# A change to a kernel

A Trainium2 kernel in raw Bass. Each change is traced through the code before it is run; then its result is given, and at the end why.

## The inputs

From the reference program:

~~~python
D_MODEL = 1024
BATCH = 1
SEQ = 128
DEPTH = 1
DEC_BATCH = 1
DEC_SEQ = 2048
PAST_LEN = 128
GRID_W = 64
MIX_W = D_MODEL
ATT_W = MIX_W // 2
RET_W = MIX_W - ATT_W
HEAD_DIM = 64
N_Q_HEADS = ATT_W // HEAD_DIM
N_KV_HEADS = 2
Q_PER_KV = N_Q_HEADS // N_KV_HEADS
KV_W = N_KV_HEADS * HEAD_DIM
N_RET_HEADS = 4
RET_DV = RET_W // N_RET_HEADS
RET_DK = RET_DV // 2
RET_QK_W = N_RET_HEADS * RET_DK
ROPE_THETA = 10000.0
Q_BLOCK = 128
RET_CHUNK = 128
N_EXPERTS = 16
EXPERT_FF = 1024
CAPACITY_FACTOR = 2
EPS = 1e-6
IN_COLS = ATT_W + 2 * KV_W + 2 * RET_QK_W + 2 * RET_W
SPLIT_POINTS = (ATT_W, ATT_W + KV_W, ATT_W + 2 * KV_W, ATT_W + 2 * KV_W + RET_QK_W,
                ATT_W + 2 * KV_W + 2 * RET_QK_W, ATT_W + 2 * KV_W + 2 * RET_QK_W + RET_W)
kernel_name = 'hymba_dit_retention_ec_step'
_drawn_inputs = setup_inputs
def setup_inputs(seed: int = 0) -> dict:
    key = jax.random.key(seed)
    ks = jax.random.split(key, 24)
    f32 = jnp.float32
    def nrm(k, shape, scale):
        return jax.random.normal(k, shape, f32) * scale
    base_decay = np.log(-np.log(1.0 - 2.0 ** (-5.0 - np.arange(N_RET_HEADS)))).astype(np.float32)
    return {
        'x_prompt': nrm(ks[0], (BATCH, SEQ, D_MODEL), 1.0),
        'x_sample': nrm(ks[1], (DEC_BATCH, DEC_SEQ, D_MODEL), 1.0),
        'cache_attn_k': nrm(ks[2], (DEC_BATCH, DEPTH, PAST_LEN, N_KV_HEADS, HEAD_DIM), 1.0),
        'cache_attn_v': nrm(ks[3], (DEC_BATCH, DEPTH, PAST_LEN, N_KV_HEADS, HEAD_DIM), 1.0),
        'state_ret': nrm(ks[4], (DEC_BATCH, DEPTH, 2, N_RET_HEADS, RET_DK, RET_DV), 0.5),
        'c': nrm(ks[5], (DEC_BATCH, D_MODEL), 1.0),
        'c_ctx': nrm(ks[6], (D_MODEL,), 1.0),
        'w_mod': nrm(ks[7], (DEPTH, D_MODEL, 6 * D_MODEL), D_MODEL ** -0.5),
        'b_mod': nrm(ks[8], (DEPTH, 6 * D_MODEL), 0.02),
        'norm1_w': 1.0 + nrm(ks[9], (DEPTH, D_MODEL), 0.02),
        'norm2_w': 1.0 + nrm(ks[10], (DEPTH, D_MODEL), 0.02),
        'w_in': nrm(ks[11], (DEPTH, D_MODEL, IN_COLS), D_MODEL ** -0.5),
        'q_norm_w': 1.0 + nrm(ks[12], (DEPTH, HEAD_DIM), 0.02),
        'k_norm_w': 1.0 + nrm(ks[13], (DEPTH, HEAD_DIM), 0.02),
        'ret_decay_logit': jnp.asarray(base_decay)[None, None, :] + nrm(ks[14], (DEPTH, 2, N_RET_HEADS), 0.1),
        'ret_gn_w': 1.0 + nrm(ks[15], (DEPTH, N_RET_HEADS, RET_DV), 0.02),
        'w_out': nrm(ks[16], (DEPTH, MIX_W, D_MODEL), MIX_W ** -0.5),
        'w_router': nrm(ks[17], (DEPTH, D_MODEL, N_EXPERTS), D_MODEL ** -0.5),
        'w_gate': nrm(ks[18], (DEPTH, N_EXPERTS, D_MODEL, EXPERT_FF), D_MODEL ** -0.5),
        'w_up': nrm(ks[19], (DEPTH, N_EXPERTS, D_MODEL, EXPERT_FF), D_MODEL ** -0.5),
        'w_down': nrm(ks[20], (DEPTH, N_EXPERTS, EXPERT_FF, D_MODEL), EXPERT_FF ** -0.5),
        'norm_f_w': 1.0 + nrm(ks[21], (D_MODEL,), 0.02),
    }
def setup_inputs(seed=0):
    import zlib
    import numpy as np
    out = dict(_drawn_inputs(seed))
    spreads = {}
    factors = {'cache_attn_k': 4.216,
     'cache_attn_v': 4.998,
     'state_ret': 3.215,
     'q_norm_w': 5.374,
     'k_norm_w': 8.168,
     'ret_gn_w': 12.875,
     'norm_f_w': 7.618,
     'norm2_w': 4.208}
    for name, (base, spread) in spreads.items():
        noise = np.random.default_rng([zlib.crc32(name.encode()), seed]).standard_normal(out[name].shape)
        drawn = base * np.exp(spread * noise) if base else spread * noise
        out[name] = __import__('jax').numpy.asarray(drawn.astype(out[name].dtype))
    for name, factor in factors.items():
        out[name] = (out[name] * factor).astype(out[name].dtype)
    return out
~~~

## The kernel

This version passes the check below. Parts that the changes do not touch are left out, as marked.

~~~python
from contextlib import ExitStack
import concourse.bass as bass
from concourse import mybir
P = 128
D = 1024
DC = D // P
T_LAT = 2048
NT = T_LAT // P
T_CTX = 128
NTA = NT + 1
GRID_W = 64
HD = 64
NQ = 8
NKV = 2
QPK = NQ // NKV
NH = NQ + NKV
ATT_W = NQ * HD
KV_W = NKV * HD
RH = 4
DK = 64
DV = 128
RQK = RH * DK
RET_W = RH * DV
IN_COLS = ATT_W + 2 * KV_W + 2 * RQK + 2 * RET_W
QK_W = ATT_W + KV_W
REST_W = IN_COLS - QK_W
NE = 16
FF = 1024
FC = FF // P
CAP = 2 * T_LAT // NE
CAP_CTX = 2 * T_CTX // NE
SLOTS = CAP + CAP_CTX
EPS = 1e-6
# ... lines 34 to 43 left out
SHIFT1, SCALE1, GATE1, SHIFT2, SCALE2, GATE2 = (n * DC for n in range(6))
LAT, CTX = 0, 1
EARLY = GATE1
NORM1, NORM2, COND, GROUPN, NV = 6 * DC, 7 * DC, 8 * DC, 10 * DC, 10 * DC + RH
def lane(count, parity, ahead=0):
    return count + (parity + ahead) // 2, (parity + ahead) % 2
class Core:
    def __init__(self, nc, ctx):
        self.nc, self.ctx = nc, ctx
        self.own = []
    def sb(self, name, shape, dt=F32):
        return self.ctx.enter_context(self.nc.sbuf_tensor(name, shape, dt))
    def ps(self, name, shape, dt=F32):
        return self.ctx.enter_context(self.nc.psum_tensor(name, shape, dt))
    def sem(self, name):
        self.own.append(self.ctx.enter_context(self.nc.semaphore(name)))
        return self.own[-1]
    def clear(self):
        with self.nc.Block() as block:
            @block.sync
            def _(sp):
                for sem in self.own:
                    self.nc.sync.sem_clear(sem)
    def sems(self, name, n):
        return [self.sem(f"{name}_{i}") for i in range(n)]
def three_pass(nc, out, w_hi, w_lo, x_hi, x_lo, first, last):
# ... lines 70 to 230 stand in the diff
        ev = k.sems("p_ev", 5)
        q_sq, q_ss, q_ms, q_rs = k.sem("p_q_sq"), k.sem("p_q_ss"), k.sem("p_q_ms"), k.sem("p_q_rs")
        q_n, q_w, q_cos, q_sin, q_rot = (k.sem(f"p_q_{n}") for n in ("n", "w", "cos", "sin", "rot"))
        qk_out, rest_out, ctx_out = k.sem("p_qk_out"), k.sem("p_rest_out"), k.sem("p_ctx_out")
        x_v = a["x_sample"][0].rearrange("(h j p) d -> h j p d", j=2, p=P)
        rope_v = a["rope"].rearrange("(h j p) c f -> h j p c f", j=2, p=P)
# ... lines 237 to 239 left out
        blocks = ctx.enter_context(ExitStack())
        block = blocks.enter_context(nc.Block())
        LOOP = NT // 2 - 2
        def tile_of(v, h, j):
            if isinstance(h, int):
                return v[h, j]
            w = v[bass.ds(h, 1), j]
            return w.rearrange("a p n -> (a p) n") if len(w.shape) == 3 else w.rearrange("a p c f -> (a p) c f")
        def over_tiles(eng, body):
            for i in range(2):
                body(i // 2, i % 2, i)
            with eng.Fori(1, LOOP + 1) as h:
# ... lines 252 to 254 left out
                body(i // 2, i % 2, i)
        def is_ctx(i):
# ... lines 257 to 276 stand in the diff
                    sp.dma_start(s["q"][NT], qk[:, 0:NQ, :].rearrange("p h f -> p (h f)")).then_inc(qk_out, 16)
                    sp.dma_start(s["kv"][NT + 1, :, 0:KV_W], qk[:, NQ:NH, :].rearrange("p h f -> p (h f)"))\
                      .then_inc(qk_out, 16)
                    sp.dma_start(a["new_attn_k"][0, 0].rearrange("t h f -> t (h f)"),
                                 qk[:, NQ:NH, :].rearrange("p h f -> p (h f)")).then_inc(ctx_out, 16)
                else:
                    sp.wait_ge(q_rot, i + 1)
                    sp.dma_start(tile_of(q_v, h, j), qk[:, 0:NQ, :].rearrange("p h f -> p (h f)")).then_inc(qk_out, 16)
                    sp.dma_start(tile_of(kv_v, h, j)[:, 0:KV_W], qk[:, NQ:NH, :].rearrange("p h f -> p (h f)"))\
# ... lines 286 to 288 left out
                if is_ctx(i):
                    sp.dma_start(s["kv"][NT + 1, :, KV_W:], pr[:, QK_W:QK_W + KV_W]).then_inc(rest_out, 16)
                    sp.dma_start(s["ret"][NT], pr[:, QK_W + KV_W:]).then_inc(rest_out, 16)
                    sp.dma_start(a["new_attn_v"][0, 0].rearrange("t h f -> t (h f)"), pr[:, QK_W:QK_W + KV_W])\
                      .then_inc(ctx_out, 16)
# ... lines 294 to 299 stand in the diff
            sp.dma_start(s["kv"][NT, :, KV_W:], a["cache_attn_v"][0, 0].rearrange("t h f -> t (h f)"))\
              .then_inc(ctx_out, 16)
            sp.wait_ge(qk_out, 32 * NTA)
            sp.wait_ge(rest_out, 32 * NTA)
            sp.wait_ge(ctx_out, 64)
        @block.tensor
# ... lines 306 to 312 stand in the diff
                        t.then_inc(turned, 1)
            def groups(h, j, i, which):
                for n in which:
                    at, w = GROUPS[n]
                    pe.wait_ge(ev[n], i)
                    if n == 0:
                        pe.wait_ge(hi_ok, i + 1)
                        pe.wait_ge(lo_ok, i + 1)
                    for c in range(DC):
# ... lines 322 to 351 stand in the diff
                at, w = GROUPS[n]
# ... lines 353 to 365 stand in the diff
            over_tiles(act, body)
        @block.vector
# ... lines 368 to 374 stand in the diff
            def split(h, j, i):
                dve.wait_ge(hi_ok, i + 1)
                nc.vector.tensor_tensor(h_lo[j][:, :, :], hT[:, :, :], h_hi[j][:, :, :].bitcast(F32), ALU.subtract)\
                    .then_inc(lo_ok, 1)
            def leave(h, j, i, n):
                at, w = GROUPS[n]
# ... lines 381 to 389 stand in the diff
                nc.vector.reduce_sum(hss[:, :], t1[:, :, :], AX).then_inc(q_ss, 1)
                dve.wait_ge(q_ss, i + 1)
                dve.wait_ge(q_rs, i)
                nc.vector.tensor_scalar(hms[:, :], hss[:, :], 1.0 / HD, EPS, ALU.mult, ALU.add).then_inc(q_ms, 1)
                if not is_ctx(i):
                    dve.wait_ge(q_w, i + 1)
                    dve.wait_ge(rope_in[j], (h + 1) * 16)
                    nc.vector.tensor_tensor(t1[:, :, :], qk[:, :, :], rope[j][:, 0:1, :].broadcast_to([P, NH, HD]),
                                            ALU.mult).then_inc(q_cos, 1)
                leave(h, j, i, 2)
                if not is_ctx(i):
# ... lines 401 to 415 stand in the diff
                    root(i + 1)
# ... lines 417 to 419 left out
                v = pr[:, 0:QK_W].rearrange("p (h f) -> p h f", f=HD)
                nc.gpsimd.tensor_tensor(t1[:, :, :], v, v, ALU.mult).then_inc(q_sq, 1)
                pool.wait_ge(q_ms, i + 1)
                nc.gpsimd.tensor_tensor(hrs[:, :], hms[:, :], half[:, :], ALU.pow).then_inc(q_rs, 1)
                pool.wait_ge(q_rs, i + 1)
                pool.wait_ge(qk_out, i * 32)
                nc.gpsimd.tensor_tensor(qk[:, :, :], v, hrs[:, :].rearrange("p (h o) -> p h o", o=1)
                                        .broadcast_to([P, NH, HD]), ALU.mult).then_inc(q_n, 1)
                pool.wait_ge(q_n, i + 1)
                nc.gpsimd.tensor_tensor(qk[:, :, :], qk[:, :, :], qk_w[:, :, :], ALU.mult).then_inc(q_w, 1)
                if not is_ctx(i):
                    pool.wait_ge(q_w, i + 1)
                    for half_at in range(2):
                        dst = t2[:, :, :].rearrange("p h (r x f) -> p h r x f", r=2, x=2)
                        src = qk[:, :, :].rearrange("p h (r x f) -> p h r x f", r=2, x=2)
                        tab = rope[j][:, 1, :].rearrange("p (r x f) -> p r x f", r=2, x=2)
                        for r in range(2):
                            ins = nc.gpsimd.tensor_tensor(
                                dst[:, :, r, half_at, :], src[:, :, r, 1 - half_at, :],
                                tab[:, r:r + 1, half_at, :].broadcast_to([P, NH, HD // 4]), ALU.mult)
                        ins.then_inc(q_sin, 1)
            over_tiles(pool, body)
        blocks.close()
        k.clear()
# ... lines 444 to 459 left out
def retention(nc, g, a, s):
    with ExitStack() as ctx:
# ... lines 462 to 472 left out
        half = k.sb("r_half", [P, RH])
# ... lines 474 to 505 left out
        y_ok, c_t, c_ok = (k.sem(f"r_{n}") for n in ("y_ok", "c_t", "c_ok"))
        c_out = k.sems("r_c_out", 2)
        blocks = ctx.enter_context(ExitStack())
        block = blocks.enter_context(nc.Block())
# ... lines 510 to 545 left out
            def load(q, j):
                i = QUAD * q + j
                if not (isinstance(i, int) and i < QUAD):
                    sp.wait_ge(kfb_ok, i - (QUAD - 1))
                src = s["ret"][i] if isinstance(i, int) else s["ret"][bass.ds(i, 1)].rearrange("a p n -> (a p) n")
                sp.dma_start(k_row[j][:, :], src[:, K0:V0]).then_inc(kv_in[j], 16)
                sp.dma_start(at_tile(vals, i, slice(None)), src[:, V0:G0]).then_inc(kv_in[j], 16)
# ... lines 553 to 794 left out
                    ins = nc.tensor.transpose(ps_a[:, c, :], qk_row[j][:, c * P:(c + 1) * P], g["ident"][:, :])
# ... lines 796 to 800 left out
                    ins = nc.tensor.transpose(ps_b[:, c, :], qfb[j][:, c, :, :].rearrange("p d f -> p (d f)"), g["ident"][:, :])
# ... lines 802 to 843 left out
                    ins = nc.tensor.transpose(ps_c[:, c, :], y[:, c * P:(c + 1) * P], g["ident"][:, :])
# ... lines 845 to 860 left out
KEY_TILES = NT + 1
BANK_W = [448, 448, 448, 448, KEY_TILES * P - 4 * 448]
# ... lines 863 to 874 left out
def attention(nc, g, a, s):
    with ExitStack() as ctx:
        k = Core(nc, ctx)
        NK = NTA + 1
        scale = HD ** -0.5
# ... lines 880 to 897 left out
        HALF = P // 2
        wm = [k.sb(f"a_wm{i}", [P, DC, w]) for i, w in enumerate((P, HALF))]
# ... lines 900 to 912 left out
        wm_in, gain_ok, whole = k.sems("a_wm_in", 2), k.sem("a_gain_ok"), k.sem("a_whole")
# ... lines 914 to 916 left out
        wmod_v = [a["w_mod"][0].rearrange("(k p) (e n) -> e p k n", p=P, n=w) for w in (P, HALF)]
        blocks = ctx.enter_context(ExitStack())
        block = blocks.enter_context(nc.Block())
# ... lines 920 to 962 left out
            def __init__(self, i):
                self.n, self.more = {-1: (0, 0), 0: (2, 0)}.get(i if isinstance(i, int) else 1,
                                                                (2 + USES0, (i - 1) * (USES // 2)))
# ... lines 966 to 1030 left out
        def _(pool):
            nc.gpsimd.memset(fold[:, :], 0.0).then_inc(fold_ok, 1)
            for half_at in range(2):
                pool.wait_ge(fold_ok, half_at + 1)
                nc.gpsimd.affine_select(out=fold[:, :], in_=fold[:, :], compare_op=ALU.not_equal, fill=1.0,
                                        base=-half_at * HD, pattern=[[-1, HD]], channel_multiplier=1).then_inc(fold_ok, 1)
# ... lines 1037 to 1080 left out
            def turn(i, h, n, bank):
                b, before = bank.next()
                pe.wait_ge(emptied[b], before)
                if n == turns_of(i)[0]:
                    pe.wait_ge(exped[segs_of(i)[-1]], i * NQ + h + 1)
                for c in range(4 * n, min(4 * n + 4, KEY_TILES)):
                    ins = nc.tensor.transpose(ps_t[b][:, c % 4, :], prob[h % 2][:, c * P:(c + 1) * P], g["ident"][:, :])
                ins.then_inc(filled[b], 1)
# ... lines 1089 to 1114 left out
            def modulation(i, n, bank):
                b, before = bank.next()
                pe.wait_ge(wm_in[n], (i + 1) * 16)
                pe.wait_ge(emptied[b], before)
                for c in range(DC):
                    ins = nc.tensor.matmul(ps_t[b][0:(P, HALF)[n], 0, 0:2], wm[n][:, c, :], g["cc"][:, c, :],
                                           start=(c == 0), stop=(c == DC - 1))
                ins.then_inc(filled[b], 1)
# ... lines 1123 to 1318 left out
                nc.vector.tensor_tensor(scale, scale, g["cols"][:, SCALE2:SCALE2 + DC].rearrange("p (e o) -> p e o", o=1)
                                        .broadcast_to([P, DC, 2]), ALU.add).then_inc(whole, 1)
                dve.wait_ge(whole, 3)
                nc.vector.tensor_scalar(g["gain"][:, 1, :, :], g["mod"][:, SCALE2:SCALE2 + DC, :], 1.0, None, ALU.add)\
                    .then_inc(gain_ok, 1)
                dve.wait_ge(gain_ok, 1)
                nc.vector.tensor_tensor(g["gain"][:, 1, :, :], g["gain"][:, 1, :, :],
                                        g["cols"][:, NORM2:NORM2 + DC].rearrange("p (e o) -> p e o", o=1)
                                        .broadcast_to([P, DC, 2]), ALU.mult).then_inc(gain_ok, 1)
# ... lines 1328 to 1363 left out
        w_hi, w_lo = k.sb("o_w_hi", [P, DC, D], F32R), k.sb("o_w_lo", [P, DC, D], F32R)
        raw = g["w_out"]
# ... lines 1366 to 1372 left out
        xn = [k.sb(f"o_xn{i}", [P, D]) for i in range(2)]
        hT = k.sb("o_hT", [P, DC, P])
        junk = k.sb("o_junk", [P, D], BF16)
        ss, ms, rs, half = (k.sb(f"o_{n}", [P, 1]) for n in ("ss", "ms", "rs", "half"))
# ... lines 1377 to 1381 left out
        raw_in, wm_in = g["w_out_in"], g["gate2_in"]
        wr_in, w_hi_ok, w_lo_ok = k.sem("o_wr_in"), k.sem("o_w_hi_ok"), k.sem("o_w_lo_ok")
        wm = raw[:, :, :].rearrange("p e (c n) -> p e c n", n=P)
        wmod_v = a["w_mod"][0].rearrange("(k p) (e n) -> e p k n", p=P, n=P)
        gate_mm, gate_ok, half_ok = k.sem("o_gate_mm"), k.sem("o_gate_ok"), k.sem("o_half_ok")
        c_in, x_in, c_hi_ok, c_lo_ok = k.sems("o_c_in", 2), k.sems("o_x_in", 2), k.sem("o_c_hi_ok"), k.sem("o_c_lo_ok")
        mixed, gated, x1_ok, sq_ok, ms_ok, rs_ok, xn_ok = (
            k.sem(f"o_{n}") for n in ("mixed", "gated", "x1_ok", "sq_ok", "ms_ok", "rs_ok", "xn_ok"))
        turned, modulated, routed, mx_ok, nm_ok, ex_ok, er_ok, aff_ok = (
            k.sem(f"o_{n}") for n in ("turned", "modulated", "routed", "mx_ok", "nm_ok", "ex_ok", "er_ok", "aff_ok"))
        x1_out, xn_out = k.sems("o_x1_out", 2), k.sems("o_xn_out", 2)
        blocks = ctx.enter_context(ExitStack())
        block = blocks.enter_context(nc.Block())
        x_v = a["x_sample"][0].rearrange("(n p) d -> n p d", p=P)
# ... lines 1396 to 1434 left out
        def _(pool):
            nc.gpsimd.memset(half[:, :], -0.5).then_inc(half_ok, 1)
            pool.wait_ge(half_ok, 1)
            def body(h, off):
                pool.wait_ge(ms_ok, 2 * h + off + 1)
                nc.gpsimd.tensor_tensor(rs[:, :], ms[:, :], half[:, :], ALU.pow).then_inc(rs_ok, 1)
            over_pairs(pool, body, HEAD, PAIRS, TAIL)
# ... lines 1442 to 1468 left out
            def turn(h, off):
                i, j = 2 * h + off, off % 2
                pe.wait_ge(xn_ok, i + 1)
                if known(h, off, 0):
                    pe.wait_ge(gate_ok, 2)
                else:
                    pe.wait_ge(modulated, i * DC)
                for c in range(DC):
                    t = nc.tensor.transpose(ps_t[:, c, :], xn[j][:, c * P:(c + 1) * P], g["ident"][:, :])
                    if c % 4 == 3:
                        t.then_inc(turned, 1)
# ... lines 1480 to 1501 left out
            def split(h, off):
                act.wait_ge(c_in[off % 2], (h + off // 2 + 1) * 16)
                if exists(h, off - 2):
                    act.wait_ge(mixed, 2 * h + off - 1)
                nc.scalar.activation(c_hi[off % 2][:, :, :], cT[off % 2][:, :, :], ACT.Copy).then_inc(c_hi_ok, 1)
# ... lines 1507 to 1543 left out
            def split(h, off):
                j = off % 2
                dve.wait_ge(c_hi_ok, 2 * h + off + 1)
                nc.vector.tensor_tensor(c_lo[j][:, :, :], cT[j][:, :, :], c_hi[j][:, :, :].bitcast(F32), ALU.subtract)\
                    .then_inc(c_lo_ok, 1)
# ... lines 1549 to 1557 left out
                    nc.vector.scalar_tensor_tensor(out=w_lo[:, c, at], in0=raw[:, c, at], scalar=g["cols"][:, GROUPN + c - RH:GROUPN + c - RH + 1],
                                                   in1=w_hi[:, c, at].bitcast(F32), op0=ALU.mult, op1=ALU.subtract).then_inc(w_lo_ok, 1)
# ... lines 1560 to 1619 left out
        wm = g["w_out"][:, :, :].rearrange("p e (c n) -> p e c n", n=P)
# ... lines 1621 to 1629 left out
        base, ahead, cand, digit = (k.sb(f"s_{n}", [P, 2], I32) for n in ("base", "ahead", "cand", "digit"))
# ... lines 1631 to 1654 left out
        ps_mod = k.ps("s_ps_mod", [P, DC, 2])
        AT_C = 16
        wm_in, wm_used, mod_ok = g["gate2_in"], k.sem("s_wm_used"), k.sem("s_mod_ok")
        iotas, made, up, step = k.sem("s_iotas"), k.sem("s_made"), k.sem("s_up"), k.sem("s_step")
        turned, affR_ok = k.sem("s_turned"), k.sem("s_affR_ok")
# ... lines 1660 to 1665 left out
        blocks = ctx.enter_context(ExitStack())
        block = blocks.enter_context(nc.Block())
# ... lines 1668 to 1699 left out
            def modulation(at):
                e, c = at // DC, at % DC
                ins = nc.tensor.matmul(ps_mod[:, e, :], wm[:, e, c, :], g["cc"][:, c, :], start=(c == 0), stop=(c == DC - 1))
                if c == DC - 1:
                    ins.then_inc(wm_used, 1)
# ... lines 1705 to 1883 left out
            nc.vector.tensor_tensor(g["mod"][:, GATE2:6 * DC, :], ps_mod[:, :, :],
                                    g["cols"][:, GATE2:6 * DC].rearrange("p (e o) -> p e o", o=1).broadcast_to([P, DC, 2]),
                                    ALU.add).then_inc(mod_ok, 1)
# ... lines 1887 to 1895 left out
def experts(nc, g, a, s):
    with ExitStack() as ctx:
        k = Core(nc, ctx)
        BC = 256
        RING = 4
# ... lines 1901 to 1903 left out
        raw = [k.sb(f"e_raw{i}", [P, DC, BC]) for i in range(RING)]
        w_hi = [k.sb(f"e_w_hi{i}", [P, DC, BC], F32R) for i in range(RING)]
        w_lo = [k.sb(f"e_w_lo{i}", [P, DC, BC], F32R) for i in range(RING)]
# ... lines 1907 to 1911 left out
        h_hi, h_lo = k.sb("e_h_hi", [P, FC, SLOTS], F32R), k.sb("e_h_lo", [P, FC, SLOTS], F32R)
        yT = k.sb("e_yT", [P, DC, SLOTS])
        yg = k.sb("e_yg", [P, 3, D])
        OWN, NB, LAST = 4, 8, NE - 1
# ... lines 1916 to 1919 left out
        half = k.sb("f_half", [P, 1])
        ctx_row = k.sb("f_ctx_row", [P, 1], I32)
        ss, ms, rs = (k.sb(f"f_{n}", [P, NTA + 3]) for n in ("ss", "ms", "rs"))
        BANKS = 6
        ps = [k.ps(f"e_ps{i}", [P, 512]) for i in range(BANKS)]
        ps_t = [k.ps(f"e_ps_t{i}", [P, 512]) for i in range(2)]
        w_in, w_hi_ok, w_lo_ok, used = k.sems("e_w_in", RING), k.sem("e_w_hi_ok"), k.sem("e_w_lo_ok"), k.sem("e_used")
# ... lines 1927 to 1934 left out
        blocks = ctx.enter_context(ExitStack())
        block = blocks.enter_context(nc.Block())
# ... lines 1937 to 2104 left out
        def _(act):
            def split(e, n):
                act.wait_ge(w_in[n % RING], (e * (PER // RING) + n // RING + 1) * 16)
                if not (isinstance(e, int) and e == 0 and n < RING):
                    act.wait_ge(mm_done, (e * PER + n - RING + 1) * 2)
                nc.scalar.activation(w_hi[n % RING][:, :, :], raw[n % RING][:, :, :], ACT.Copy).then_inc(w_hi_ok, 1)
# ... lines 2111 to 2128 left out
            def body(e, last):
                for n in range(PER):
# ... lines 2131 to 2146 left out
                    else:
                        for half_at in range(2):
# ... lines 2149 to 2153 left out
                            for lo, hi, who in ((0, CAP, LAT), (CAP, SLOTS, CTX)):
                                nc.scalar.activation(yT[:, c, lo:hi], ps[q % BANKS][:, lo:hi], ACT.Copy,
                                                     scale=g["mod"][:, GATE2 + c, who:who + 1]).then_inc(yT_ok, 1)
# ... lines 2157 to 2160 left out
            def square(i, rows):
                m = rows.shape[0]
                act.wait_ge(sq_ok, i)
                nc.scalar.activation(junk[0:m, :], rows, ACT.Square, accum_out=ss[0:m, i:i + 1]).then_inc(sq_ok, 1)
# ... lines 2165 to 2169 left out
        def _(dve):
            def split(e, n):
                dve.wait_ge(w_hi_ok, e * PER + n + 1)
                nc.vector.tensor_tensor(w_lo[n % RING][:, :, :], raw[n % RING][:, :, :], w_hi[n % RING][:, :, :].bitcast(F32),
                                        ALU.subtract).then_inc(w_lo_ok, 1)
            def rows(e):
# ... lines 2176 to 2195 left out
            def mean(i, m=P):
# ... lines 2197 to 2205 left out
            def body(e, last):
                for n in range(PER):
# ... lines 2208 to 2212 left out
                    if n < 8 and n % 2:
# ... lines 2214 to 2221 left out
                        nc.vector.tensor_tensor(h_lo[:, n - 1:n + 1, :], hT[:, :, :], h_hi[:, n - 1:n + 1, :].bitcast(F32),
                                                ALU.subtract).then_inc(h_lo_ok, 1)
# ... lines 2224 to 2245 left out
def build(nc, a):
    s = {"q": nc.dram_tensor("s_q", (NTA + 1, P, ATT_W), F32).ap(),
         "kv": nc.dram_tensor("s_kv", (NTA + 1, P, 2 * KV_W), F32).ap(),
         "ct": nc.dram_tensor("s_ct", (NTA + 1, P, D), F32).ap(),
         "x1": nc.dram_tensor("s_x1", (NTA, P, D), F32).ap(),
         "xn": nc.dram_tensor("s_xn", (NTA, P, D), F32).ap(),
         "ret": nc.dram_tensor("s_ret", (NTA + 1, P, REST_W - KV_W), F32).ap()}
    with ExitStack() as ctx:
        k = Core(nc, ctx)
        g = {"ident": k.sb("ident", [P, P]), "mod": k.sb("mod", [P, 6 * DC, 2]),
             "cols": k.sb("cols", [P, NV]), "cc": k.sb("cc", [P, DC, 2]),
# ... lines 2257 to 2270 stand in the diff
            g["w_out"], g["w_out_in"], g["gate2_in"] = k2.sb("w_out", [P, DC, D]), k2.sem("w_out_in"), k2.sem("gate2_in")
            attention(nc, g, a, s)
            g["aff"] = k2.sb("aff", [P, NTA, WAYS, NE])
            output_projection(nc, g, a, s)
            selection(nc, g, a, s)
            k2.clear()
        experts(nc, g, a, s)
_INS = ["x_prompt", "x_sample", "cache_attn_k", "cache_attn_v", "state_ret", "c", "c_ctx", "w_mod", "b_mod",
        "norm1_w", "norm2_w", "w_in", "q_norm_w", "k_norm_w", "ret_decay_logit", "ret_gn_w", "w_out", "w_router",
# ... lines 2280 to 2282 left out
def rope_table():
# ... lines 2284 to 2286 left out
    at = np.arange(T_LAT)
# ... lines 2288 to 2303 left out
    for name, shape in _OUTS:
# ... lines 2305 to 2308 left out
~~~

## The check

Each version is built for the chip and then run in the instruction-level simulator with its race detector on. The run must end, and the outputs must be finite and agree with the reference within bounds. A version can fail by a data race, a semaphore race, a deadlock, NaN or inf, wrong values, a read of memory that it has not written, or a refusal by the build. The simulator fills memory that was never written with NaN and refuses most reads of bytes that still belong to an earlier tile.

## Change 1, to the kernel above

~~~diff
--- before.py
+++ after.py
@@ -70,161 +70,49 @@
     nc.tensor.matmul(out, w_hi, x_hi, start=first, stop=False)
     nc.tensor.matmul(out, w_hi, x_lo, start=False, stop=False)
     return nc.tensor.matmul(out, w_lo, x_hi, start=False, stop=last)
-class FirstRows:
-    def __init__(self, k):
-        self.x = k.sb("p_x0", [P, D])
-        self.rope = k.sb("p_rope0", [P, 2, HD])
-        self.qk_w = k.sb("p_qkw", [P, NH, HD])
-        self.half = k.sb("p_half", [P, NH])
-        self.ss, self.ms, self.rs = (k.sb(f"p_{n}", [P, 2]) for n in ("ss", "ms", "rs"))
-        self.psT = k.ps("p_psT", [P, DC, P])
-        self.consts, self.w_row_in = k.sem("p_consts"), k.sem("p_w_row_in")
-        self.x_in, self.rope_in = k.sems("p_x_in", 2), k.sems("p_rope_in", 2)
-        self.sq, self.mean, self.rstd = k.sem("p_sq"), k.sem("p_mean"), k.sem("p_rstd")
-        self.xn, self.turned = k.sem("p_xn"), k.sem("p_turned")
-def conditioning_and_projection_weights(nc, g, w_hi, w_lo, a, f):
+def project(nc, g, a, s):
     with ExitStack() as ctx:
         k = Core(nc, ctx)
         GC = 256
         NG = EARLY * P // GC
-        NB = 4
+        with ExitStack() as shared:
+            k1 = Core(nc, shared)
+            raw = k1.sb("p_raw", [P, DC, IN_COLS])
+            wm = k1.sb("m_wm", [P, NG, DC, GC])
+        w_lo = k.sb("p_w_lo", [P, DC, IN_COLS], F32R)
+        w_hi = k.sb("p_w_hi", [P, DC, IN_COLS], F32R)
         rows = k.sb("m_rows", [NV, P])
         cols, cc = g["cols"], g["cc"]
         ce = k.sb("m_ce", [P, DC, 2])
-        wm = [k.sb(f"m_wm{i}", [P, DC, GC]) for i in range(NB)]
-        raw = [k.sb(f"m_raw{i}", [P, IN_COLS]) for i in range(2)]
-        ps_cols = k.ps("m_ps_cols", [P, NV])
-        ps_mod = k.ps("m_ps_mod", [P, EARLY, 2])
-        rows_in, ident_in, ident_ok = k.sem("m_rows_in"), k.sem("m_ident_in"), k.sem("m_ident_ok")
-        cols_t, cols_ok, ce_ok, c_step = k.sem("m_cols_t"), k.sem("m_cols_ok"), k.sem("m_ce_ok"), k.sem("m_c_step")
-        c_ok, mod_ok = k.sem("m_c_ok"), k.sem("m_mod_ok")
-        wm_in, wm_used, raw_in = k.sems("m_wm_in", NB), k.sems("m_wm_used", NB), k.sems("m_raw_in", 2)
-        hi_ok, lo_ok = k.sem("m_hi_ok"), k.sem("m_lo_ok")
-        wmod_v = a["w_mod"][0].rearrange("(k p) (q b n) -> q b p k n", p=P, n=GC, b=NB)
-        blocks = ctx.enter_context(ExitStack())
-        block = blocks.enter_context(nc.Block())
-        @block.sync
-        def _(sp):
-            for n, (v, at) in enumerate([(a["b_mod"][0], 0), (a["norm1_w"][0], NORM1), (a["norm2_w"][0], NORM2),
-                                         (a["c"][0], COND), (a["c_ctx"], COND + DC),
-                                         (a["ret_gn_w"][0].rearrange("h v -> (h v)"), GROUPN)]):
-                m = v.shape[0] // P
-                sp.dma_start(rows[at:at + m, :], v.rearrange("(k p) -> k p", p=P)).then_inc(rows_in, 16)
-            for b in range(NB):
-                sp.dma_start(wm[b][:, :, :], wmod_v[0, b]).then_inc(wm_in[b], 16)
-            sp.dma_start(f.x[:, :], a["x_sample"][0, 0:P, :]).then_inc(f.x_in[0], 16)
-            sp.dma_start(f.rope[:, :, :], a["rope"][0:P]).then_inc(f.rope_in[0], 16)
-            sp.dma_start(f.qk_w[:, 0:NQ, :], a["q_norm_w"][0].rearrange("(o q f) -> o q f", o=1, q=1)
-                         .broadcast_to([P, NQ, HD])).then_inc(f.w_row_in, 16)
-            sp.dma_start(f.qk_w[:, NQ:NH, :], a["k_norm_w"][0].rearrange("(o q f) -> o q f", o=1, q=1)
-                         .broadcast_to([P, NKV, HD])).then_inc(f.w_row_in, 16)
-            with sp.Fori(1, NG // NB) as q:
-                for b in range(NB):
-                    sp.wait_ge(wm_used[b], q)
-                    sp.dma_start(wm[b][:, :, :], wmod_v[bass.ds(q, 1), b].rearrange("a p k n -> (a p) k n"))\
-                      .then_inc(wm_in[b], 16)
-        @block.gpsimd
-        def _(pool):
-            nc.gpsimd.memset(g["ident"][:, :], 0.0).then_inc(ident_in, 1)
-            pool.wait_ge(ident_in, 1)
-            nc.gpsimd.affine_select(out=g["ident"][:, :], in_=g["ident"][:, :], compare_op=ALU.not_equal, fill=1.0,
-                                    base=0, pattern=[[-1, P]], channel_multiplier=1).then_inc(ident_ok, 1)
-            pool.wait_ge(f.consts, 1)
-            pool.wait_ge(f.mean, 1)
-            nc.gpsimd.tensor_tensor(f.rs[:, 0:1], f.ms[:, 0:1], f.half[:, 0:1], ALU.pow).then_inc(f.rstd, 1)
-        @block.tensor
-        def _(pe):
-            pe.wait_ge(rows_in, 96)
-            pe.wait_ge(ident_ok, 1)
-            nc.tensor.transpose(ps_cols[:, :], rows[:, :], g["ident"][0:NV, 0:NV]).then_inc(cols_t, 1)
-            pe.wait_ge(c_ok, 1)
-            for q in range(NG // NB):
-                for b in range(NB):
-                    pe.wait_ge(wm_in[b], 16 * (q + 1))
-                    for h in range(GC // P):
-                        e = (q * NB + b) * (GC // P) + h
-                        for c in range(DC):
-                            mm = nc.tensor.matmul(ps_mod[:, e, :], wm[b][:, c, h * P:(h + 1) * P], cc[:, c, :],
-                                                  start=(c == 0), stop=(c == DC - 1))
-                    mm.then_inc(wm_used[b], 1)
-            pe.wait_ge(f.xn, 1)
-            for c in range(DC):
-                t = nc.tensor.transpose(f.psT[:, c, :], f.x[:, c * P:(c + 1) * P], g["ident"][:, :])
-                if c % 4 == 3:
-                    t.then_inc(f.turned, 1)
-        @block.scalar
-        def _(act):
-            def load(c):
-                act.dma_start(raw[c % 2][:, :], a["w_in"][0, c * P:(c + 1) * P, :]).then_inc(raw_in[c % 2], 16)
-            load(0)
-            load(1)
-            act.wait_ge(cols_ok, 1)
-            nc.scalar.activation(ce[:, :, :], cols[:, COND:COND + 2 * DC].rearrange("p (s k) -> p k s", s=2), ACT.Exp, scale=-1.0)\
-                .then_inc(ce_ok, 1)
-            act.wait_ge(f.x_in[0], 16)
-            nc.scalar.activation(f.psT[:, :, :].rearrange("p c n -> p (c n)"), f.x[:, :], ACT.Square, accum_out=f.ss[:, 0:1])\
-                .then_inc(f.sq, 1)
-            for c in range(DC):
-                act.wait_ge(raw_in[c % 2], 16 * (c // 2 + 1))
-                nc.scalar.activation(w_hi[:, c, :], raw[c % 2][:, :], ACT.Copy).then_inc(hi_ok, 1)
-                if c + 2 < DC:
-                    act.wait_ge(lo_ok, c + 1)
-                    load(c + 2)
-        @block.vector
-        def _(dve):
-            dve.wait_ge(cols_t, 1)
-            nc.vector.tensor_copy(cols[:, :], ps_cols[:, :]).then_inc(cols_ok, 1)
-            dve.wait_ge(ce_ok, 1)
-            nc.vector.tensor_scalar(ce[:, :, :], ce[:, :, :], 1.0, None, ALU.add).then_inc(c_step, 1)
-            dve.wait_ge(c_step, 1)
-            nc.vector.reciprocal(ce[:, :, :], ce[:, :, :]).then_inc(c_step, 1)
-            dve.wait_ge(c_step, 2)
-            nc.vector.tensor_tensor(cc[:, :, :], ce[:, :, :], cols[:, COND:COND + 2 * DC].rearrange("p (s k) -> p k s", s=2),
-                                    ALU.mult).then_inc(c_ok, 1)
-            nc.vector.memset(f.half[:, :], -0.5).then_inc(f.consts, 1)
-            dve.wait_ge(f.sq, 1)
-            nc.vector.tensor_scalar(f.ms[:, 0:1], f.ss[:, 0:1], 1.0 / D, EPS, ALU.mult, ALU.add).then_inc(f.mean, 1)
-            for c in range(DC):
-                if c == 2:
-                    dve.wait_ge(f.rstd, 1)
-                    nc.vector.tensor_scalar(f.x[:, :], f.x[:, :], f.rs[:, 0:1], None, ALU.mult).then_inc(f.xn, 1)
-                dve.wait_ge(hi_ok, c + 1)
-                nc.vector.tensor_tensor(w_lo[:, c, :], raw[c % 2][:, :], w_hi[:, c, :].bitcast(F32), ALU.subtract)\
-                    .then_inc(lo_ok, 1)
-            for b in range(NB):
-                dve.wait_ge(wm_used[b], NG // NB)
-            nc.vector.tensor_tensor(g["mod"][:, 0:EARLY, :], ps_mod[:, :, :],
-                                    cols[:, 0:EARLY].rearrange("p (e o) -> p e o", o=1).broadcast_to([P, EARLY, 2]),
-                                    ALU.add).then_inc(mod_ok, 1)
-            dve.wait_ge(mod_ok, 1)
-            nc.vector.tensor_scalar(g["gain"][:, 0, :, :], g["mod"][:, SCALE1:SCALE1 + DC, :], 1.0, None, ALU.add).then_inc(mod_ok, 1)
-            dve.wait_ge(mod_ok, 2)
-            nc.vector.tensor_tensor(g["gain"][:, 0, :, :], g["gain"][:, 0, :, :],
-                                    cols[:, NORM1:NORM1 + DC].rearrange("p (e o) -> p e o", o=1).broadcast_to([P, DC, 2]),
-                                    ALU.mult).then_inc(mod_ok, 1)
-        blocks.close()
-        k.clear()
-def project(nc, g, w_hi, w_lo, a, s, f):
-    with ExitStack() as ctx:
-        k = Core(nc, ctx)
+        mod_row = [k.sb(f"m_row{i}", [2, GC]) for i in range(2)]
         GROUPS = [(n, min(512, IN_COLS - n)) for n in range(0, IN_COLS, 512)]
-        x = [f.x, k.sb("p_x1", [P, D])]
+        x = [k.sb(f"p_x{i}", [P, D]) for i in range(2)]
         junk = k.sb("p_junk", [P, D], BF16)
-        ss, ms, rs, half = f.ss, f.ms, f.rs, f.half
+        ss, ms, rs = (k.sb(f"p_{n}", [P, 2]) for n in ("ss", "ms", "rs"))
+        half = k.sb("p_half", [P, NH])
         hT = k.sb("p_hT", [P, DC, P])
         h_hi = [k.sb(f"p_hhi{i}", [P, DC, P], F32R) for i in range(2)]
         h_lo = [k.sb(f"p_hlo{i}", [P, DC, P], F32R) for i in range(2)]
         pr = k.sb("p_pr", [P, IN_COLS])
-        rope = [f.rope, k.sb("p_rope1", [P, 2, HD])]
-        qk_w = f.qk_w
+        rope = [k.sb(f"p_rope{i}", [P, 2, HD]) for i in range(2)]
+        qk_w = k.sb("p_qkw", [P, NH, HD])
         qk = k.sb("p_qk", [P, NH, HD])
         t1 = k.sb("p_t1", [P, NH, HD])
         t2 = k.sb("p_t2", [P, NH, HD])
         hss, hms, hrs = (k.sb(f"p_{n}", [P, NH]) for n in ("hss", "hms", "hrs"))
-        psT = f.psT
+        psT = k.ps("p_psT", [P, DC, P])
         psP = [k.ps(f"p_psP{i}", [P, 512]) for i in range(5)]
-        consts, w_row_in, x_in, rope_in = f.consts, f.w_row_in, f.x_in, f.rope_in
-        sq, mean, rstd, xn, turned = f.sq, f.mean, f.rstd, f.xn, f.turned
+        ps_m = k.ps("m_ps", [P, NV + EARLY * 2])
+        ps_cols, ps_mod = ps_m[:, 0:NV], ps_m[:, NV:].rearrange("p (e w) -> p e w", w=2)
+        rows_in, ident_in, ident_ok = k.sem("m_rows_in"), k.sem("m_ident_in"), k.sem("m_ident_ok")
+        cols_t, cols_ok, ce_ok, c_step = k.sem("m_cols_t"), k.sem("m_cols_ok"), k.sem("m_ce_ok"), k.sem("m_c_step")
+        c_ok, mod_ok, row_mm, row_ok, mod_t = (k.sem(f"m_{n}") for n in ("c_ok", "mod_ok", "row_mm", "row_ok", "mod_t"))
+        wm_in, raw_in = k.sems("m_wm_in", NG), k.sems("p_raw_in", DC)
+        w_hi_ok, w_lo_ok = k.sem("p_w_hi_ok"), k.sem("p_w_lo_ok")
+        wmod_v = a["w_mod"][0].rearrange("(k p) (b n) -> b p k n", p=P, n=GC)
+        consts, w_row_in = k.sem("p_consts"), k.sem("p_w_row_in")
+        x_in, rope_in = k.sems("p_x_in", 2), k.sems("p_rope_in", 2)
+        sq, mean, rstd, xn, turned = (k.sem(f"p_{n}") for n in ("sq", "mean", "rstd", "xn", "turned"))
         modulated = k.sem("p_modulated")
         hi_ok, lo_ok = k.sem("p_hi_ok"), k.sem("p_lo_ok")
         mm = k.sems("p_mm", 5)
@@ -257,20 +145,28 @@
             return isinstance(i, int) and i == NT
         def is_first(i):
             return isinstance(i, int) and i == 0
+        def is_second(i):
+            return isinstance(i, int) and i == 1
+        VECTORS = [(a["b_mod"][0], 0), (a["norm1_w"][0], NORM1), (a["norm2_w"][0], NORM2),
+                   (a["c"][0], COND), (a["c_ctx"], COND + DC), (a["ret_gn_w"][0].rearrange("h v -> (h v)"), GROUPN)]
+        def small_rows(eng, vectors):
+            for v, at in vectors:
+                m = v.shape[0] // P
+                eng.dma_start(rows[at:at + m, :], v.rearrange("(k p) -> k p", p=P)).then_inc(rows_in, 16)
         @block.sync
         def _(sp):
             def load(h, j, i):
-                if not is_first(i):
+                if not is_first(i) and not is_second(i):
                     sp.wait_ge(turned, (i - 1) * 2)
                 src = a["x_prompt"][0] if is_ctx(i) else tile_of(x_v, h, j)
                 sp.dma_start(x[j][:, :], src).then_inc(x_in[j], 16)
                 if not is_ctx(i):
-                    if not is_first(i):
+                    if not is_first(i) and not is_second(i):
                         sp.wait_ge(q_sin, (i - 1) * 2)
                         sp.wait_ge(q_cos, i - 1)
                     sp.dma_start(rope[j][:, :, :], tile_of(rope_v, h, j)).then_inc(rope_in[j], 16)
             def body(h, j, i):
-                if not is_ctx(i):
+                if not is_ctx(i) and not is_first(i):
                     load(*lane(h, j, 1), i + 1)
                 if is_ctx(i):
                     sp.wait_ge(q_w, i + 1)
@@ -294,6 +190,17 @@
                 else:
                     sp.dma_start(tile_of(kv_v, h, j)[:, KV_W:], pr[:, QK_W:QK_W + KV_W]).then_inc(rest_out, 16)
                     sp.dma_start(tile_of(ret_v, h, j), pr[:, QK_W + KV_W:]).then_inc(rest_out, 16)
+            small_rows(sp, VECTORS[3:])
+            for b in range(NG):
+                sp.dma_start(wm[:, b, :, :], wmod_v[b]).then_inc(wm_in[b], 16)
+            for c in range(DC):
+                sp.dma_start(raw[:, c, :], a["w_in"][0, c * P:(c + 1) * P, :]).then_inc(raw_in[c], 16)
+                if c == 3:
+                    load(0, 1, 1)
+            sp.dma_start(qk_w[:, 0:NQ, :], a["q_norm_w"][0].rearrange("(o q f) -> o q f", o=1, q=1)
+                         .broadcast_to([P, NQ, HD])).then_inc(w_row_in, 16)
+            sp.dma_start(qk_w[:, NQ:NH, :], a["k_norm_w"][0].rearrange("(o q f) -> o q f", o=1, q=1)
+                         .broadcast_to([P, NKV, HD])).then_inc(w_row_in, 16)
             over_tiles(sp, body)
             sp.dma_start(s["kv"][NT, :, 0:KV_W], a["cache_attn_k"][0, 0].rearrange("t h f -> t (h f)"))\
               .then_inc(ctx_out, 16)
@@ -306,7 +213,8 @@
         def _(pe):
             def turn(h, j, i):
                 pe.wait_ge(xn, i + 1)
-                pe.wait_ge(modulated, i * DC)
+                if not is_first(i):
+                    pe.wait_ge(modulated, i * DC)
                 for c in range(DC):
                     t = nc.tensor.transpose(psT[:, c, :], x[j][:, c * P:(c + 1) * P], g["ident"][:, :])
                     if c % 4 == 3:
@@ -322,30 +230,73 @@
                         last = three_pass(nc, psP[n][:, 0:w], h_hi[j][:, c, :], h_lo[j][:, c, :],
                                           w_hi[:, c, at:at + w], w_lo[:, c, at:at + w], c == 0, c == DC - 1)
                     last.then_inc(mm[n], 1)
+            def modulation(b):
+                if b >= 2:
+                    pe.wait_ge(row_ok, b - 1)
+                pe.wait_ge(wm_in[b], 16)
+                for c in range(DC):
+                    mm_row = nc.tensor.matmul(psP[3 + b % 2][0:2, 0:GC], cc[:, c, :], wm[:, b, c, :], start=(c == 0), stop=(c == DC - 1))
+                mm_row.then_inc(row_mm, 1)
+            def turn_modulation(b):
+                pe.wait_ge(row_ok, b + 1)
+                for n in range(GC // P):
+                    t = nc.tensor.transpose(ps_mod[:, b * (GC // P) + n, :], mod_row[b % 2][:, n * P:(n + 1) * P], g["ident"][0:2, 0:2])
+                t.then_inc(mod_t, 1)
+            def first_tile():
+                pe.wait_ge(hi_ok, 1)
+                pe.wait_ge(lo_ok, 1)
+                for c in range(DC):
+                    pe.wait_ge(w_hi_ok, c + 1)
+                    pe.wait_ge(w_lo_ok, c + 1)
+                    for n, (at, w) in enumerate(GROUPS):
+                        last = three_pass(nc, psP[n][:, 0:w], h_hi[0][:, c, :], h_lo[0][:, c, :],
+                                          w_hi[:, c, at:at + w], w_lo[:, c, at:at + w], c == 0, c == DC - 1)
+                        if c == DC - 1:
+                            last.then_inc(mm[n], 1)
+                    if c == 4:
+                        turn(0, 1, 1)
             def body(h, j, i):
+                if is_first(i):
+                    first_tile()
+                    return
                 groups(h, j, i, (0, 1, 2))
                 if not is_ctx(i):
                     turn(*lane(h, j, 1), i + 1)
                 groups(h, j, i, (3, 4))
+            pe.wait_ge(rows_in, 96)
+            pe.wait_ge(ident_ok, 1)
+            nc.tensor.transpose(ps_cols, rows[:, :], g["ident"][0:NV, 0:NV]).then_inc(cols_t, 1)
+            pe.wait_ge(c_ok, 1)
+            for b in range(NG):
+                modulation(b)
+                if b == 2:
+                    turn(0, 0, 0)
+                if b >= 1:
+                    turn_modulation(b - 1)
+            turn_modulation(NG - 1)
             over_tiles(pe, body)
         @block.scalar
         def _(act):
             def square(h, j, i):
                 act.wait_ge(x_in[j], (h + 1) * 16)
-                act.wait_ge(sq, i)
-                act.wait_ge(mean, i)
+                if not is_first(i):
+                    act.wait_ge(sq, i)
+                    act.wait_ge(mean, i)
                 nc.scalar.activation(junk[:, :], x[j][:, :], ACT.Square, accum_out=ss[:, 0:1]).then_inc(sq, 1)
             def modulate(h, j, i):
                 who = CTX if is_ctx(i) else LAT
-                act.wait_ge(hi_ok, i)
-                act.wait_ge(lo_ok, i)
+                if is_first(i):
+                    act.wait_ge(mod_ok, 3)
+                else:
+                    act.wait_ge(hi_ok, i)
+                    act.wait_ge(lo_ok, i)
                 for c in range(DC):
                     if c % 4 == 0:
                         act.wait_ge(turned, i * 2 + c // 4 + 1)
                     nc.scalar.activation(hT[:, c, :], psT[:, c, :], ACT.Identity, bias=g["mod"][:, SHIFT1 + c, who:who + 1],
                                          scale=g["gain"][:, 0, c, who:who + 1]).then_inc(modulated, 1)
                 act.wait_ge(modulated, i * DC + DC)
-                if not is_first(i):
+                if not is_first(i) and not is_second(i):
                     act.wait_ge(mm[4], i - 1)
                 nc.scalar.activation(h_hi[j][:, :, :], hT[:, :, :], ACT.Copy).then_inc(hi_ok, 1)
             def leave(h, j, i, n):
@@ -353,13 +304,38 @@
                 act.wait_ge(mm[n], i + 1)
                 act.wait_ge(rest_out, i * 32)
                 nc.scalar.activation(pr[:, at:at + w], psP[n][:, 0:w], ACT.Copy).then_inc(ev[n], 1)
+            def keep_row(b):
+                act.wait_ge(row_mm, b + 1)
+                if b >= 2:
+                    act.wait_ge(mod_t, b - 1)
+                nc.scalar.activation(mod_row[b % 2][:, :], psP[3 + b % 2][0:2, 0:GC], ACT.Copy).then_inc(row_ok, 1)
+            def weights_hi(c):
+                act.wait_ge(raw_in[c], 16)
+                act.wait_ge(row_mm, min(NG, ((c + 1) * IN_COLS - 1) // (DC * GC) + 1))
+                nc.scalar.activation(w_hi[:, c, :], raw[:, c, :], ACT.Copy).then_inc(w_hi_ok, 1)
+            small_rows(act, VECTORS[:3])
+            act.dma_start(x[0][:, :], tile_of(x_v, 0, 0)).then_inc(x_in[0], 16)
+            act.dma_start(rope[0][:, :, :], tile_of(rope_v, 0, 0)).then_inc(rope_in[0], 16)
+            act.wait_ge(cols_ok, 1)
+            nc.scalar.activation(ce[:, :, :], cols[:, COND:COND + 2 * DC].rearrange("p (s k) -> p k s", s=2), ACT.Exp, scale=-1.0)\
+                .then_inc(ce_ok, 1)
+            square(0, 0, 0)
+            for b in range(NG):
+                keep_row(b)
+                if b >= NG - 3 and b < NG - 1:
+                    weights_hi(b - (NG - 3))
             modulate(0, 0, 0)
+            for c in range(2, DC):
+                weights_hi(c)
+                if c == 4:
+                    square(0, 1, 1)
+            modulate(0, 1, 1)
             def body(h, j, i):
-                if not is_ctx(i):
+                if not is_ctx(i) and not is_first(i):
                     square(*lane(h, j, 1), i + 1)
                 act.wait_ge(q_w, i)
                 leave(h, j, i, 1)
-                if not is_ctx(i):
+                if not is_ctx(i) and not is_first(i):
                     modulate(*lane(h, j, 1), i + 1)
                 leave(h, j, i, 3)
                 leave(h, j, i, 4)
@@ -368,7 +344,8 @@
         def _(dve):
             def normalise(h, j, i):
                 dve.wait_ge(sq, i + 1)
-                dve.wait_ge(rstd, i)
+                if not is_first(i):
+                    dve.wait_ge(rstd, i)
                 nc.vector.tensor_scalar(ms[:, 0:1], ss[:, 0:1], 1.0 / D, EPS, ALU.mult, ALU.add).then_inc(mean, 1)
                 dve.wait_ge(rstd, i + 1)
                 nc.vector.tensor_scalar(x[j][:, :], x[j][:, :], rs[:, 0:1], None, ALU.mult).then_inc(xn, 1)
@@ -381,9 +358,39 @@
                 dve.wait_ge(mm[n], i + 1)
                 dve.wait_ge(q_w if n == 0 else rest_out, i if n == 0 else i * 32)
                 nc.vector.tensor_copy(pr[:, at:at + w], psP[n][:, 0:w]).then_inc(ev[n], 1)
+            def weights_lo(c):
+                dve.wait_ge(w_hi_ok, c + 1)
+                nc.vector.tensor_tensor(w_lo[:, c, :], raw[:, c, :], w_hi[:, c, :].bitcast(F32), ALU.subtract)\
+                    .then_inc(w_lo_ok, 1)
+            dve.wait_ge(cols_t, 1)
+            nc.vector.tensor_copy(cols[:, :], ps_cols).then_inc(cols_ok, 1)
+            dve.wait_ge(ce_ok, 1)
+            nc.vector.tensor_scalar(ce[:, :, :], ce[:, :, :], 1.0, None, ALU.add).then_inc(c_step, 1)
+            dve.wait_ge(c_step, 1)
+            nc.vector.reciprocal(ce[:, :, :], ce[:, :, :]).then_inc(c_step, 1)
+            dve.wait_ge(c_step, 2)
+            nc.vector.tensor_tensor(cc[:, :, :], ce[:, :, :], cols[:, COND:COND + 2 * DC].rearrange("p (s k) -> p k s", s=2),
+                                    ALU.mult).then_inc(c_ok, 1)
+            nc.vector.memset(half[:, :], -0.5).then_inc(consts, 1)
+            normalise(0, 0, 0)
+            weights_lo(0)
+            weights_lo(1)
+            dve.wait_ge(mod_t, NG)
+            nc.vector.tensor_tensor(g["mod"][:, 0:EARLY, :], ps_mod, cols[:, 0:EARLY].rearrange("p (e o) -> p e o", o=1)
+                                    .broadcast_to([P, EARLY, 2]), ALU.add).then_inc(mod_ok, 1)
+            dve.wait_ge(mod_ok, 1)
+            nc.vector.tensor_scalar(g["gain"][:, 0, :, :], g["mod"][:, SCALE1:SCALE1 + DC, :], 1.0, None, ALU.add).then_inc(mod_ok, 1)
+            dve.wait_ge(mod_ok, 2)
+            nc.vector.tensor_tensor(g["gain"][:, 0, :, :], g["gain"][:, 0, :, :], cols[:, NORM1:NORM1 + DC]
+                                    .rearrange("p (e o) -> p e o", o=1).broadcast_to([P, DC, 2]), ALU.mult).then_inc(mod_ok, 1)
             split(0, 0, 0)
+            for c in range(2, DC):
+                weights_lo(c)
+                if c == 4:
+                    normalise(0, 1, 1)
+            split(0, 1, 1)
             def body(h, j, i):
-                if not is_ctx(i):
+                if not is_ctx(i) and not is_first(i):
                     normalise(*lane(h, j, 1), i + 1)
                 leave(h, j, i, 0)
                 dve.wait_ge(q_sq, i + 1)
@@ -401,15 +408,22 @@
                     dve.wait_ge(q_cos, i + 1)
                     dve.wait_ge(q_sin, i * 2 + 2)
                     nc.vector.tensor_tensor(qk[:, :, :], t1[:, :, :], t2[:, :, :], ALU.add).then_inc(q_rot, 1)
-                    split(*lane(h, j, 1), i + 1)
+                    if not is_first(i):
+                        split(*lane(h, j, 1), i + 1)
             over_tiles(dve, body)
         @block.gpsimd
         def _(pool):
             def root(i):
                 pool.wait_ge(mean, i + 1)
-                pool.wait_ge(xn, i)
+                if not is_first(i):
+                    pool.wait_ge(xn, i)
                 nc.gpsimd.tensor_tensor(rs[:, 0:1], ms[:, 0:1], half[:, 0:1], ALU.pow).then_inc(rstd, 1)
+            nc.gpsimd.memset(g["ident"][:, :], 0.0).then_inc(ident_in, 1)
+            pool.wait_ge(ident_in, 1)
+            nc.gpsimd.affine_select(out=g["ident"][:, :], in_=g["ident"][:, :], compare_op=ALU.not_equal, fill=1.0,
+                                    base=0, pattern=[[-1, P]], channel_multiplier=1).then_inc(ident_ok, 1)
             pool.wait_ge(consts, 1)
+            root(0)
             pool.wait_ge(w_row_in, 32)
             def body(h, j, i):
                 if not is_ctx(i):
@@ -2257,14 +2271,7 @@
              "gain": k.sb("gain", [P, 2, DC, 2]),
              "token": k.sb("token", [P, NE, 3], I32), "gates": k.sb("gates", [P, NE, 3]),
              "xg_in": k.sem("e_xg_in"), "y_out": k.sem("e_y_out")}
-        with ExitStack() as c2:
-            k2 = Core(nc, c2)
-            w_hi = k2.sb("w_in_hi", [P, DC, IN_COLS], F32R)
-            w_lo = k2.sb("w_in_lo", [P, DC, IN_COLS], F32R)
-            rows = FirstRows(k2)
-            conditioning_and_projection_weights(nc, g, w_hi, w_lo, a, rows)
-            project(nc, g, w_hi, w_lo, a, s, rows)
-            k2.clear()
+        project(nc, g, a, s)
         retention(nc, g, a, s)
         with ExitStack() as c2:
             k2 = Core(nc, c2)
~~~

### Trace

1. The diff in order:
   - Both helper blocks go. `project` allocates `raw` and `wm` under the closed stack `shared`, then `w_lo`, `w_hi` and the rest, and one PSUM tensor `ps_m` for `ps_cols` and `ps_mod`.
   - SP: new prologue loads (rows, `wm`, `raw`, tile 1, `qk_w`); body 0 no longer loads.
   - PE: `modulation`, `turn_modulation`, `first_tile`.
   - ACT: `keep_row`, `weights_hi`, tiles 0 and 1 in the prologue.
   - DVE: `weights_lo`, the conditioning chain, `normalise` and `split` for tiles 0 and 1.
   - Pool: identity and `root(0)`.
   - `build` calls only `project`.

2. Layout. IN_COLS is 512+256+512+1024 = 2304. `raw` is 8*2304*4 = 73728 bytes per partition. NG = 16*128/256 = 8, so `wm` is 8*8*256*4 = 65536, at 73728 to 139264 from the base. When `shared` closes, `w_lo` takes 0 to 73728, exactly `raw`, and `w_hi` takes 73728 to 147456, over all of `wm`. Every later tensor lies above 147456. The aliases are therefore `w_lo` on `raw` and `w_hi` on `wm`.

3. Does `w_hi` destroy a `wm` batch before its matmuls? Batch b covers 8192b to 8192(b+1); chunk c of `w_hi` covers 9216c to 9216(c+1). The guard is `row_mm >= min(NG, ((c + 1) * IN_COLS - 1) // (DC * GC) + 1)`. For c=0 it is 2303//2048+1 = 2, and bytes to 9216 touch batches 0 and 1. For c=1 it is 3, touching batches 1 and 2. For c=2 it is 4, for c=7 it is min(8, 9) = 8. `row_mm` rises on each batch's last matmul, and each batch waited for its own `wm_in[b]`, so the DMA write is ordered too. Closed by that wait.

4. Does `w_lo` destroy unread `raw`? `weights_lo(c)` waits `w_hi_ok >= c + 1`, so ACT has finished reading `raw[:, c, :]`, itself after `raw_in[c] >= 16`. The DVE instruction reads and writes the same elements at the same addresses, 4 bytes each. The Trainium skill gives `tensor_tensor` no 2-port mode, so no half-way port order arises. Chunks do not cross. Closed.

5. Space. Weights 147456; rows, ce and mod_row 2624; x 8192; junk 2048; hT 4096; h_hi and h_lo 16384; pr 9216; rope 1024; qk_w, qk, t1, t2 10240; small ones under 400. That is about 201.7 KB, and the globals add about 1.8 KB: about 203500 against about 212,800. PSUM: psT 2 banks, psP 5, `ps_m` 116 floats in 1, so 8 of 8. Both fit.

6. Conditioning. The six vectors fill 48+8+8+8+8+4 = 84 rows, and six DMAs give `rows_in` 96, the full total. The transpose fills `ps_cols`, DVE copies, and the first write of `ps_mod` into that bank comes after `c_ok`, which follows `cols_ok`. The final DVE read waits `mod_t >= 8`, and PE writes the bank no more. No collision there.

7. Modulation rows. The matmul takes stationary `cc[:, c, :]` 128x2 and moving 128x256, giving a 2x256 output in `psP[3 + b % 2]`. For b=2, PE waits `row_ok >= 1`, so row 0 has been copied out; for b=7, `row_ok >= 6`. `mod_row[b % 2]` is rewritten at b=2 after `mod_t >= 1`, at b=7 after 6. `turn_modulation(b)` transposes 2x128 with `ident[0:2, 0:2]` into columns 2b and 2b+1 of `ps_mod`, and batch b holds w_mod columns from 256b. The indices agree. `first_tile` writes psP[3] and [4] only after `row_ok >= 8` from `turn_modulation(7)`.

8. Can the prologue deadlock? PE at b=2 calls `turn(0,0,0)` and needs `xn >= 1`. ACT runs `square(0,0,0)` before its first `keep_row`; DVE gives `mean`, Pool runs `root(0)` after identity and `consts`, DVE gives `xn`. None needs rows. ACT at b=5 and b=6 runs `weights_hi(0)` and `(1)`, needing `row_mm` 2 and 3, already met. DVE runs `weights_lo(0)`, `(1)`, then waits `mod_t >= 8`, which needs only `keep_row(7)`. ACT then waits `mod_ok >= 3`, which DVE supplies. No cycle.

9. First tile. `modulate(0,0,0)` raises `modulated` to 8 and `hi_ok` to 1; `split` gives `lo_ok` 1. PE waits chunk by chunk on `w_hi_ok` and `w_lo_ok`. At c=4 it calls `turn(0,1,1)`: `xn >= 2`, `modulated >= 8`. DVE reaches `normalise(0,1,1)` after `weights_lo(4)`, ACT squares tile 1 after `weights_hi(4)`, and Pool runs `root(1)` at the head of body 0 (`mean >= 2`, `xn >= 1`), once `w_row_in` reaches 32 from waitless DMAs. `psT` is rewritten after ACT has read it. Interleaved accumulation is in five separate banks, each with one `start` at c=0, so no written-bits are cleared by another group.

10. Is a skipped wait nonzero? For i=0 and i=1 the removed waits asked for 0, as in `turned >= (i - 1) * 2` and `mm[4] >= i - 1`. `modulate(0,1,1)` keeps `hi_ok >= 1` and `lo_ok >= 1` before rewriting `hT`, and `square(0,1,1)` keeps `mean >= 1` before rewriting `ss`. Equivalent.

11. Handover to body 1. SP loads tile 2 into `x[0]` after `turned >= 2`, and reloads `rope[0]` after `q_sin >= 2`, `q_cos >= 1`; ACT waits `x_in[0] >= 32`. Square needs `sq >= 2`, `modulate` needs `turned >= 5` and `mm[4] >= 1` before `h_hi[0]` is rewritten, and PE runs tile 2's `turn` with `xn >= 3`, `modulated >= 16`. PE's tile 1 groups need `ev[n] >= 1`, `hi_ok >= 2`, `lo_ok >= 2`, all supplied. A middle trip at h=3, tile 6, and the context tile 16 use the old code. Pool's lines 417 to 419 and the declarations at 237 to 239 are left out and not judged.

12. Semaphores: about 66 in `project`, all in `k.own` and cleared after the block closes; `k1` owns none. `x_in[0]` is raised first from the ACT queue, then from SP after `turned >= 2`, which follows ACT's wait for 16.

13. Weighing. No fault is found. The riskiest access is ACT's write of `w_hi` over `wm`, closed by the `row_mm` wait in `weights_hi`; next is `w_lo` in place over `raw`, closed by `w_hi_ok`. What remains open is whether the builder objects to handles used after their stack closed, which no printed line suggests. The forecast is a pass.

Verdict before the run: it passes the check (chance of passing: 84 in 100).

### Result

The version failed with a data race.

~~~text
RaceCondition: Single-core race (core 0)
READ(p_rope0) without proper synchronization with prior op WRITE(p_rope0) that updates p_rope_in_0 to 16, but this READ only waited on p_rope_in_0 >= 0. The prior op is SDMA packets on HWDGE queue of Activation (qActDynamicHW) engines 0,1,2,3,4,5,6,7,8,9,10,11,12,13,14,15 (#4 on engine 0).
Prior Instruction I-1340 : ACT DMACopy out=[dt.float32@p_rope0_set:[[128, 128], [1, 128]]] in=[dt.float32@in_rope_set:[[128, 128], [1, 128]]] queue=qActDynamicHW mode=Copy oob_is_err=True cce_op=AluOpType.bypass single_packet=False ant_dge_precooked=True  update:S[p_rope_in_0]+=16
Current Instruction I-1883 :  PL TensorTensor wait:S[p_q_w]>=1 out=[dt.float32@p_t2_set:[[640, 128], [64, 10], [1, 16]]] in=[dt.float32@p_qk_set+16:[[640, 128], [64, 10], [1, 16]], dt.float32@p_rope0_set+64:[[128, 128], [0, 10], [1, 16]]] op=AluOpType.mult 
~~~

## Trying a fix

The message says that a Pool multiply, having waited for `p_q_w` at 1, reads `p_rope0` into `p_t2` but has waited for `p_rope_in_0` only at 0; the unordered write is ACT's DMA. The printed Pool body never waits for `rope_in`. Before, SP issued `f.rope` ahead of both `f.qk_w` loads, so `w_row_in` at 32 covered the rope writes on the same rings. Change 1 moves tile 0's load to ACT with `act.dma_start(rope[0][:, :, :]`, and that cover is gone. DVE's own `rope_in` wait comes after `q_ms`, which Pool uses, so it gives no order. Pool needs `rope_in[0]` at 16. Tile 1 stays before `qk_w` on SP, and later loads precede the stores counted by `qk_out`, so one prologue wait suffices and the early ACT load stays.

~~~diff
--- before.py
+++ after.py
@@ -426,4 +426,5 @@
             root(0)
             pool.wait_ge(w_row_in, 32)
+            pool.wait_ge(rope_in[0], 16)
             def body(h, j, i):
                 if not is_ctx(i):
~~~

Pool reaches body 0 only after all 16 increments of ACT's rope load, so its sine reads of tile 0 are ordered. The next increment of `rope_in[0]` comes from tile 2's load, after `q_sin` at 2 and therefore after this wait. ACT issues the load without waiting on Pool, so no cycle arises, and no space or semaphore is added. The remaining risk is a second fault that the first hid, likely in the new handover to body 1. Chance of passing: 87 in 100.

The patched version passed the check.

The pass confirms that the missing wait on tile 0's rope load was the fault, and it shows no second fault behind it; the patched version was not run on a chip. The patch cures the race and keeps ACT's early load. The wait stands earlier than the read needs: Pool's tile 0 work before the rotation, `root(i + 1)` included, now waits for the rope too. A wait for `rope_in[j]` at `(h + 1) * 16` could instead stand just before the `for half_at in range(2)` loop in Pool's body.

## Why change 1 failed

The deciding rule is in the Trainium skill's page on DMA: only the full completion count shows that a load has landed, and an engine's semaphore write lands after that engine's earlier writes. Before the change, the second half protected Pool, through a wait on loads issued later from the same queue. Nothing puts the writes of a load issued from ACT ahead of those semaphore writes. A chip has the same unordered pair and could read stale rope; the load starts early, so a bad read may be rare (not run).

The trace in hindsight. No step visited the Pool read of `rope[j]`. Step 12 noticed that `x_in[0]` is "raised first from the ACT queue, then from SP", but checked only x. The next prologue line moves `rope[0]` to the ACT queue in the same way. Step 9 took `w_row_in` as a liveness matter only ("reaches 32 from waitless DMAs") and did not ask what else that wait had ordered. Step 11 followed the tile 2 rope reload through `q_sin` and `q_cos` but never its arrival at Pool.

Listing the readers of `rope` would have shown two: DVE, behind `dve.wait_ge(rope_in[j], (h + 1) * 16)`, and Pool, whose body prints no such wait between `pool.wait_ge(q_w, i + 1)` and the multiply. Step 13 ranked the aliases as the riskiest accesses, although their guards in steps 3 and 4 hold; the moved load was riskier. Its claim that only the builder's view of the closed handles remained open was false, since Pool's read of the rope was open too. The patched version needed one more wait on Pool and no change to the aliases.

To carry over. When a load moves to another engine's DMA queue, list every engine that reads the buffer and find, for each, what orders its read after that load's full count, for example its own wait on the load's semaphore, a signal from an engine that has waited for it, or a wait for the full count of a later DMA of the same queue on the same rings. A wait on a later DMA of the old queue may have been its only cover.
